# A change to a kernel

A Trainium2 kernel in raw Bass. Each change is traced through the code before it is run; then its result is given, and at the end why.

## The inputs

From the reference program:

~~~python
D_MODEL = 1024
BATCH = 1
SEQ = 256
DEPTH = 2
HEAD_DIM = 64
N_HEAD_SLOTS = D_MODEL // HEAD_DIM
MIX_WIDTH = N_HEAD_SLOTS * HEAD_DIM
HEADS_PER_MIXER = N_HEAD_SLOTS // 2
KV_HEADS = 2
GROUP = HEADS_PER_MIXER // KV_HEADS
HQ = HEADS_PER_MIXER * HEAD_DIM
KVW = KV_HEADS * HEAD_DIM
Q_BLOCK = 128
NSA_CMP_LEN = 32
NSA_CMP_STRIDE = 16
NSA_SEL_LEN = 64
NSA_SEL_TOP = 8
NSA_WINDOW = 512
NSA_FORCE = 1e4
SWA_WINDOW = 128
MOBA_BLOCK = 256
MOBA_TOP = 3
MOBA_Q_CHUNK = 32
REL_BUCKETS = 32
REL_MAX_DIST = 128
D_FF = ((8 * D_MODEL // 3 + 255) // 256) * 256
RMS_EPS = 1e-6
NEG = -1e30
AB_WIDTH = HQ + 6 * KVW + 3 * HEADS_PER_MIXER + HQ + 2 * KVW
CD_WIDTH = HQ + 2 * KVW + 3 * HQ
N_EVEN = (DEPTH + 1) // 2
N_ODD = DEPTH // 2
DEPTH_2 = 1
MIX_WIDTH_2 = D_MODEL
ATTN_WIDTH = MIX_WIDTH_2 // 2
N_Q_HEADS = ATTN_WIDTH // HEAD_DIM
N_KV_HEADS = 2
KV_WIDTH = N_KV_HEADS * HEAD_DIM
TOK_WIDTH = MIX_WIDTH_2 - ATTN_WIDTH
N_TOK_HEADS = TOK_WIDTH // HEAD_DIM
CHUNK = 128
def setup_inputs(seed=0):
    out = dict(first_inputs(seed))
    for name, value in second_inputs(seed + 1).items():
        if name != "x":
            out[name + "_2"] = value
    return out
def setup_inputs(seed=0):
    import zlib
    import numpy as np
    out = dict(_drawn_inputs(seed))
    spreads = {}
    factors = {'swa_sinks': 8.0,
     'b_ada_2': 5.744,
     'g_norm1_2': 5.083,
     'g_q_2': 8.0,
     'g_k_2': 8.0,
     'g_tok_v_2': 8.0,
     'b_s_2': 8.0,
     'g_attn_out_2': 7.397,
     'g_tok_out_2': 7.247,
     'g_norm2_2': 5.274,
     'b_conv_2': 8.0}
    for name, (base, spread) in spreads.items():
        noise = np.random.default_rng([zlib.crc32(name.encode()), seed]).standard_normal(out[name].shape)
        drawn = base * np.exp(spread * noise) if base else spread * noise
        out[name] = __import__('jax').numpy.asarray(drawn.astype(out[name].dtype))
    for name, factor in factors.items():
        out[name] = (out[name] * factor).astype(out[name].dtype)
    return out
~~~

## The kernel

This version passes the check below. Parts that the changes do not touch are left out, as marked.

~~~python
import math
from contextlib import ExitStack
import numpy as np
import concourse.bass as bass
from concourse import mybir
F32 = mybir.dt.float32
F32R = mybir.dt.float32r
ALU = mybir.AluOpType
ACT = mybir.ActivationFunctionType
AX = mybir.AxisListType.X
P = 128
D = 1024
KT = D // P
S = 256
QT = S // P
HD = 64
H = 8
G = 2
FF = 2816
FT = FF // P
REL = 32
NCMP, CLEN, CSTR = 15, 32, 16
EPS = 1e-6
BIG = 1e30
UW = 1024
COPIES = 16
RING = 6
MW = 3 * D
MC = MW // 2
AB_UNITS, CD_UNITS, SB_UNITS = 24, 27, 24
FFN_UNITS = 3 * FT
BASE = {}
# ... lines 33 to 37 left out
N_UNITS = _p
CONST = {}
# ... lines 40 to 45 left out
CONST_COLS = _c
EARLY = {}
# ... lines 48 to 51 left out
EARLY_COLS = _c
PARAM = {}
# ... lines 54 to 59 left out
PARAM_COLS = _c
def rel_bucket(dist):
    n = np.maximum(dist, 0)
    nf = np.maximum(n, 1).astype(np.float32)
    large = 16 + (np.log(nf / np.float32(16)) / np.float32(math.log(8.0)) * np.float32(16)).astype(np.int32)
    return np.where(n < 16, n, np.minimum(large, 31))
# ... lines 66 to 68 left out
    def put(name, a, to=c, where=CONST):
        at, n = where[name]
        a = np.asarray(a, np.float32).reshape(a.shape[0], -1)
        assert a.shape[1] == n, name
        to[:a.shape[0], at:at + n] = a
# ... lines 74 to 120 left out
class Count:
    def __init__(self, sem):
        self.sem, self.n, self.i, self.per = sem, 0, None, 0
    def inc(self, ins):
        ins.then_inc(self.sem, 1)
        self.n += 1
        return ins
    def now(self):
        return self.n if self.i is None else self.i * self.per + self.n
    def enter(self, i, per):
        self.i, self.per, self.first = i, per, self.n
    def leave(self, turns):
        assert self.n - self.first == self.per, (self.n - self.first, self.per)
        self.n = self.first + turns * self.per
        self.i = None
def build_program(nc, A):
    with ExitStack() as ctx:
        def sb(name, shape, dt=F32):
            return ctx.enter_context(nc.sbuf_tensor(name, shape, dt))
        def sem(name):
            return ctx.enter_context(nc.semaphore(name))
# ... lines 142 to 159 left out
        tt = otok[:, :, :].rearrange("p q (k s) -> p (q k) s", s=S)
        sn = sb("sn", [P, 2, 512])
        pr = sb("pr", [P, 2, 512])
        pt = sb("pt", [P, 2, 512])
        sq = sb("sq", [P, 2, 512])
        lnms = sb("lnms", [P, S])
        rstd = sb("rstd", [P, S])
# ... lines 167 to 189 left out
        bank = [ctx.enter_context(nc.psum_tensor(f"bank{i}", [P, 512], F32)) for i in range(8)]
        def const(name, rows=P):
            at, n = CONST[name]
            return con[0:rows, at:at + n]
        def param(name, rows=P):
            at, n = PARAM[name]
            return par[0:rows, at:at + n]
        def early_const(name, rows=P):
            at, n = EARLY[name]
            return early[0:rows, at:at + n]
        ident, ones = const("ident"), const("ones")
# ... lines 201 to 228 left out
        sq_ready = sem("sq_ready")
        sq_used = sem("sq_used")
        pair_ready = sem("pair_ready")
# ... lines 232 to 296 left out
        NORMS = ["A0", "B0", "A1", "B1", "A2", "B2", "A3", "B3", "A4", "A5", "A6"]
        MISC = ["table", "bc", "mod0a", "cmpk", "kcT", "cmpv", "vrep", "mod0g", "cscore", "gates", "gatesT", "cpt0",
# ... lines 299 to 302 left out
        NPROJ = {"ab": 16, "cd": 18, "sb": 14}
        VALUES = {"ab": (range(13, 16), 0), "cd": (range(13, 18), 3), "sb": (range(5, 10), 8)}
        ATT = {"ab": [(0, 5, 2, 0, 0), (8, 5, 3, 1, 0), (16, 9, 4, 2, 8)], "cd": [(24, 0, 4, 0, 0)],
               "sb": [(32, 0, 4, 0, None)]}
        gates_f = sq[0:24, 0, S:2 * S]
        MIX_ORDER = (2, 3, 0, 1)
        def mix_src(b):
            if b < 2:
                return sn[:, b, :]
            return proj[:, 5 + 2 * (b - 2):7 + 2 * (b - 2), :].rearrange("p a s -> p (a s)")
        def slot_of(a):
            return 0 if 24 <= a < 32 else a % 2
        def slot_freed(a):
            return a if 24 <= a < 32 else a - 1
        def proj_bank(phase, e):
            last = NPROJ[phase] - e
            return bank[4 + e % 2] if last > 2 else bank[4 - last]
# ... lines 320 to 325 left out
        def mod_jobs(m):
            return [(m, k, n * MC, MC) for k in range(KT) for n in range(2)]
        JOBS = ([(0, k, n * D, D) for n in range(2) for k in range(KT)] + [(0, k, 2 * D, D) for k in range(KT)]
                + mod_jobs(1) + mod_jobs(2) + mod_jobs(3) + mod_jobs(4) + mod_jobs(5))
        JOBS_AT_START = 2 * KT
        JOBS_END = [JOBS_AT_START + KT + 2 * KT * m for m in range(6)]
        assert JOBS_END[-1] == len(JOBS)
        SHARED_JOBS = range(4, 11)
        def jobs_done(phase, e):
            if phase == "ab":
                return JOBS_AT_START + min(KT, e + 1) + min(SHARED_JOBS[0], max(0, e - 9))
            at = JOBS_END[2 if phase == "cd" else 4]
            n = NPROJ[phase]
            if phase == "cd":
                return at + min(10, (e * 5 + 5) // 8)
            return at + min(n // 2, (e + 1) // 2) if e < 100 else at + min(16, n // 2 + (e - 99))
        start_slots = ([acc0[:, 2 * D:3 * D], sn[:, :, :].rearrange("p a b -> p (a b)"),
                        pr[:, :, :].rearrange("p a b -> p (a b)")]
                       + [modbuf[:, :, :].rearrange("p a b -> p (a b)")[:, n * D:(n + 1) * D] for n in range(3)]
                       + [otok[:, q, :] for q in range(QT)]
                       + [vt[:, :, :, :].rearrange("p q a b -> p (q a b)")[:, 0:D]])
        SLOTS = len(start_slots)
        def job_value(q):
            return 16 * ((q - JOBS_AT_START) // 2 + 1)
        def job_buffer(q):
            width = JOBS[q][3]
            if q < JOBS_AT_START:
                return start_slots[q % SLOTS], start_full[q % SLOTS], 16 * (q // SLOTS + 1)
            return modbuf[:, q % 2, 0:width], mod_full[q % 2], job_value(q)
        mod_src = [A["mod_w"][m] for m in range(4)] + [A["w_ada"][:, 0:MW], A["w_ada"][:, MW:2 * MW]]
        def cls(p):
            return p % 3, p // 3 + 1
        def wait_unit(eng, p):
            c, n = cls(p)
            eng.wait_ge(unit_used[c], n)
        Y_UNIT = {"ab": BASE["ab"] + 16, "cd": BASE["cd"] + 18, "sb": BASE["sb"] + 14}
        FIDX = {"f0": 0, "f1": 1, "f2": 2}
        def wait_y(eng, phase, b):
            if phase in Y_UNIT:
                wait_unit(eng, Y_UNIT[phase] + 2 * b + 1)
            elif b < 3:
                eng.wait_ge(y_ready, 3 * FIDX[phase] + b + 1)
            else:
                wait_unit(eng, BASE[phase] + 3 * FT - 1)
        def bcast(ap, shape):
            return ap.broadcast_to(shape)
        def add_pairs(eng, tensor_tensor, norm):
            n = NORMS.index(norm)
            for b in range(4):
                eng.wait_ge(sq_ready, 4 * n + b + 1)
                tensor_tensor(sq[:, b % 2, 0:S], sq[:, b % 2, 0:S], sq[:, b % 2, S:2 * S],
                              ALU.add).then_inc(pair_ready, 1)
        def do_job(eng, ops, q):
            m, k, col, width = JOBS[q]
            src, landed, value = job_buffer(q)
            eng.wait_ge(landed, value)
            dst = acc0[:, col:col + width]
            cc = cvec[:, 0, :] if m < 4 else csil[:, :]
            if q >= 1:
                eng.wait_ge(mod_used, q)
            if k == 0:
                ops.tensor_scalar(dst, src, cc[:, 0:1], None, ALU.mult).then_inc(mod_used, 1)
            else:
                ops.scalar_tensor_tensor(out=dst, in0=src, scalar=cc[:, k:k + 1], in1=dst,
                                         op0=ALU.mult, op1=ALU.add).then_inc(mod_used, 1)
        block = ctx.enter_context(nc.Block())
        @block.sync
        def _(sp):
            def load_unit(p, b=None, i=None):
                if p >= N_UNITS and i is None:
                    return
                c, n = cls(p)
                slot = p % RING
                if i is None:
                    if p >= RING:
                        sp.wait_ge(lo_ready[c], n - 2)
                    src = A["weights"][p]
                else:
                    sp.wait_ge(lo_ready[c], i * 2 + (n - 2))
                    src = A["weights"][bass.ds(i * RING + p, 1)].rearrange("o p n -> (o p) n")
                sp.dma_start(raw[:, slot, :], src).then_inc(raw_full[slot], 16)
            def load_job(q):
                m, k, col, width = JOBS[q]
                depth = SLOTS if q < JOBS_AT_START else 2
                if q >= depth:
                    sp.wait_ge(mod_used, q - depth + 1)
                dst, landed, _ = job_buffer(q)
                sp.dma_start(dst, mod_src[m][k * P:(k + 1) * P, col:col + width]).then_inc(landed, 16)
# ... lines 414 to 452 left out
            def ffn(base, m):
                def step(t, i=None, jobs=False):
# ... lines 455 to 460 left out
                    if jobs:
# ... lines 462 to 464 left out
                        src = mod_src[m][bass.ds(i * P, P), n * MC:(n + 1) * MC]
                        sp.dma_start(modbuf[:, q % 2, :], src).then_inc(mod_full[q % 2], 16)
                step(0)
                step(1)
# ... lines 469 to 473 left out
            def jobs_between(phase, e, done):
                up = (jobs_done(phase, e) if e < NPROJ[phase] else done if e < NPROJ[phase] + 2 else
                      JOBS_END[5] if phase == "sb" else min(done + 2, JOBS_END[3]))
                for q in range(done, up):
                    load_job(q)
                return up
# ... lines 480 to 492 left out
            for b in range(4):
                sp.wait_ge(out_ready, b + 1)
                sp.dma_start(A["out"][:, 2 * b:2 * b + 2, :], tt[:, 2 * b:2 * b + 2, :]).then_inc(out_stored, 16)
            sp.wait_ge(out_stored, 64)
        @block.gpsimd
        def _(pool):
            def split_low(b, par_=None, i=None):
                slot = 3 * (b % 2) + 2
                n = b + 1
                pool.wait_ge(hi_ready[2], n if i is None else i * 2 + n)
                nc.gpsimd.tensor_tensor(wL[:, slot, :], raw[:, slot, :], wH[:, slot, :].bitcast(F32),
                                        ALU.subtract).then_inc(lo_ready[2], 1)
            nc.gpsimd.memset(strips[:, :, :], 0.0).then_inc(cw_zero, 1)
            nc.gpsimd.memset(epst[:, :], EPS).then_inc(eps_ready, 1)
            def plain(first, last):
                for b in range(first, last):
                    split_low(b)
            def looped(b0):
                with pool.Fori(0, 8) as i:
                    split_low(b0, i=i)
                    split_low(b0 + 1, i=i)
            def zero_acc1():
                nc.gpsimd.memset(acc1, 0.0).then_inc(acc_zero, 1)
            def pairs(norm):
                add_pairs(pool, nc.gpsimd.tensor_tensor, norm)
            f0, cd, f1, sb0, f2 = (BASE[f] // 3 for f in ("f0", "cd", "f1", "sb", "f2"))
            pairs("A0")
            plain(0, 6)
            for n in SHARED_JOBS:
                q = JOBS_END[0] + n
                _, _, col, width = JOBS[q]
                pool.wait_ge(job_scaled, 2 * (n - SHARED_JOBS[0] + 1))
                pool.wait_ge(mod_used, q)
                acc = acc0[:, col:col + width]
                nc.gpsimd.tensor_tensor(acc, acc, modbuf[:, q % 2, :], ALU.add).then_inc(mod_used, 1)
            plain(6, f0 + 1)
            pairs("A1")
            wait_y(pool, "ab", 3)
            zero_acc1()
            plain(f0 + 1, f0 + 3)
# ... lines 533 to 536 left out
            pairs("A3")
            wait_y(pool, "cd", 3)
            zero_acc1()
            plain(f1 + 1, f1 + 3)
# ... lines 541 to 550 left out
        def _(act):
            chain = Count(act_done)
            def link(ins):
                chain.inc(ins)
                act.wait_ge(chain.sem, chain.now())
            class Cursor:
                at = 0
            hi = Cursor()
            def split_high(p, i=None):
                c, n = cls(p)
                slot = p % RING
                if i is None:
                    act.wait_ge(raw_full[slot], 16 * (p // RING + 1))
                    if p >= RING:
                        act.wait_ge(unit_used[c], n - 2)
                else:
                    act.wait_ge(raw_full[slot], i * 16 + 16 * (p // RING + 1))
                    act.wait_ge(unit_used[c], i * 2 + (n - 2))
                nc.scalar.activation(wH[:, slot, :], raw[:, slot, :], ACT.Copy).then_inc(hi_ready[c], 1)
            def split_upto(n):
                while hi.at < min(n, N_UNITS):
                    split_high(hi.at)
                    hi.at += 1
            def norm_rstd(n):
                act.wait_ge(sq_used, 4 * n + 4)
                link(nc.scalar.activation(lnms[:, :], bank[6][:, 0:S], ACT.Ln, bias=epst[:, 0:1], scale=1.0 / D))
                nc.scalar.activation(rstd[:, :], lnms[:, :], ACT.Exp, scale=-0.5).then_inc(rstd_ready, 1)
            def squares(n, ready, src):
                for b in range(4):
                    ready(b)
                    if 4 * n + b >= 2:
                        act.wait_ge(sq_used, 4 * n + b - 1)
                    nc.scalar.activation(sq[:, b % 2, :], src(b), ACT.Square).then_inc(sq_ready, 1)
            def norm_a(a, split_first=False):
                n = NORMS.index(f"A{a}")
                squares(n, lambda b: act.wait_ge(x_landed, 16) if a == 0 else act.wait_ge(x_ready, 4 * a - 4 + b + 1),
                        lambda b: xfl[:, b * 512:(b + 1) * 512])
                norm_rstd(n)
                if split_first:
                    split_upto(2)
                if a < 6:
                    for b in range(4):
                        act.wait_ge(hf_ready, 4 * a + b + 1)
                        if b == 0:
                            act.wait_ge(misc_taken, misc[f"mod{a}a"] + 1)
                        for k in range(2 * b, 2 * b + 2):
                            last = nc.scalar.activation(hH[:, k, :], tt[:, k, :], ACT.Identity,
                                                        bias=mv[:, a, k:k + 1])
                        last.then_inc(hH_ready, 1)
            def norm_b(i, phase):
                n = NORMS.index(f"B{i}")
                squares(n, lambda b: wait_y(act, phase, b), lambda b: bank[b][:, :])
                norm_rstd(n)
            def take_proj(phase, e, dst, scale=1.0, func=ACT.Copy):
                wait_unit(act, BASE[phase] + e)
                nc.scalar.activation(dst, proj_bank(phase, e)[:, 0:S], func, scale=scale).then_inc(proj_done, 1)
            def take_value(phase, e, func=ACT.Copy):
                tiles, first = VALUES[phase]
                n = first + e - tiles[0]
                if e - tiles[0] >= 2:
                    act.wait_ge(v_turned, n - 1)
                take_proj(phase, e, sq[:, n % 2, 0:S], func=func)
            def exp_rows(a, buf, src_banks=None):
                act.wait_ge(neg_ready, a + 1)
                if src_banks is None:
                    cuts = ((0, P), (P, 3 * P))
                else:
                    cuts = ((0, S), (S, 2 * S))
                for q, (lo, up) in enumerate(cuts):
                    src = sn[:, buf, lo:up] if src_banks is None else src_banks[:, lo:up]
                    last = nc.scalar.activation(pr[:, buf, lo:up], src, ACT.Exp, bias=nm[:, a, q:q + 1],
                                                scale=-1.0, accum_out=sm[:, a, q:q + 1])
                last.then_inc(prob_ready, 1)
            def oT_high(o0, n=4):
                for b in range(n):
                    act.wait_ge(oT_psum, o0 + b + 1)
                    nc.scalar.activation(hHf[:, b * 512:(b + 1) * 512], bank[4 + b % 2][:, :],
                                         ACT.Copy).then_inc(oTH_ready, 1)
            def ffn(phase, norm):
                base = BASE[phase]
                g0 = TILE0[phase]
                def step(t, i=None):
                    def at(n, per):
                        return n if i is None else i * per + n
# ... lines 635 to 643 left out
                    else:
# ... lines 645 to 650 left out
                        act.wait_ge(conv_ready, at(t + 1, 2))
                        nc.scalar.activation(sn[:, t % 2, 0:S], pr[:, t % 2, 0:S], ACT.Silu).then_inc(silu_ready, 1)
                    act.wait_ge(af_ready, at(g0 + t + 1, 2))
                    if t >= 2:
# ... lines 655 to 677 left out
            for e in range(16):
                split_upto(min(e + 5, 27))
                if e == 12:
                    act.wait_ge(cmp_sub, 1)
                    nc.scalar.activation(pr[:, 0, 0:S], sn[:, 0, 0:S], ACT.Exp, scale=-1.0).then_inc(cmp_exp, 1)
                if e == 15:
                    act.wait_ge(misc_psum, misc["cpt1"] + 1)
# ... lines 685 to 695 left out
            def scale_half(n, half):
                q = JOBS_END[0] + n
                _, k, col, width = JOBS[q]
                src, landed, value = job_buffer(q)
                cols = slice(half * width // 2, (half + 1) * width // 2)
                act.wait_ge(landed, value)
                nc.scalar.activation(src[:, cols], src[:, cols], ACT.Copy,
                                     scale=cvec[:, 0, k:k + 1]).then_inc(job_scaled, 1)
# ... lines 704 to 731 left out
            for h in range(H + 1):
# ... lines 733 to 735 left out
                if h < H:
                    act.wait_ge(zabs_ready, h + 1)
                    link(nc.scalar.activation(stick_sp[h % 2], stick_sp[h % 2], ACT.Exp, scale=-1.0))
                    nc.scalar.activation(stick_sp[h % 2], stick_sp[h % 2], ACT.Ln,
                                         bias=ones[:, 0:1]).then_inc(zlog_ready, 1)
                if h >= 1:
                    act.wait_ge(fw_ready, h)
# ... lines 743 to 753 left out
            for e in range(14):
                split_upto(min(base + e + 5, end + 3))
                if e < 5:
                    take_proj("sb", e, proj[:, e, :])
                    act.wait_ge(proj_done, PROJ0["sb"] + e + 1)
                    nc.scalar.activation(tt[:, e, :], proj[:, e, :], ACT.Square).then_inc(qk_sq, 1)
                elif e == 5:
                    take_value("sb", e)
                    act.wait_ge(qk_ms, 5)
                    for n, src in enumerate((bank[2][:, :], bank[3][:, :], bank[6][:, 0:S])):
                        dst = qk_rs[n]
                        link(nc.scalar.activation(dst, src, ACT.Ln, bias=epst[:, 0:1], scale=1.0 / HD))
                        nc.scalar.activation(dst, dst, ACT.Exp, scale=-0.5).then_inc(qk_rstd, 1)
                elif e < 10:
                    take_value("sb", e, func=ACT.Gelu_apprx_tanh)
                else:
                    if e == 13:
                        nc.scalar.preload_act_table_set("natural_log_exp_and_others")
                        act.wait_ge(tokv_ms, 1)
                        link(nc.scalar.activation(small[:, 16:32], small[:, 0:16], ACT.Ln, bias=epst[:, 0:1],
                                                  scale=1.0 / HD))
                        nc.scalar.activation(small[:, 32:48], small[:, 16:32], ACT.Exp, scale=-0.5
                                             ).then_inc(tokv_rstd, 1)
                        exp_rows(32, 0, bank[4])
                        exp_rows(33, 1, bank[5])
                    take_proj("sb", e, proj[:, e - 5, :], func=ACT.Gelu_apprx_tanh)
            nc.scalar.preload_act_table_set("natural_log_exp_and_others")
            for a in range(34, 40):
                if a >= 34:
                    act.wait_ge(pt_psum, a - 1)
                exp_rows(a, a % 2, bank[4 + a % 2])
            act.wait_ge(tokms, 1)
            link(nc.scalar.activation(lnms[:, :], bank[2][:, 0:S], ACT.Ln, bias=epst[:, 0:1], scale=1.0 / 512))
            nc.scalar.activation(rstd[:, :], lnms[:, :], ACT.Exp, scale=-0.5).then_inc(tokrstd, 1)
            def mix_high(n):
                b = MIX_ORDER[n]
                act.wait_ge(mixf_ready, n + 1)
                nc.scalar.activation(hHf[:, b * 512:(b + 1) * 512], mix_src(b), ACT.Copy).then_inc(mixH_ready, 1)
            mix_high(0)
            mix_high(1)
            act.wait_ge(otok_ready, 3)
            for q in range(QT):
                link(nc.scalar.activation(sn[:, q, :], otok[:, q, 0:512], ACT.Square,
                                          accum_out=small[:, 48 + q:49 + q]))
            link(nc.scalar.activation(small[:, 50:52], small[:, 48:50], ACT.Ln, bias=epst[:, 0:1], scale=1.0 / 512))
# ... lines 799 to 807 left out
        def _(dve):
            chain = Count(dve_done)
            def link(ins):
                chain.inc(ins)
                dve.wait_ge(chain.sem, chain.now())
            class Cursor:
                at = 0
                job = 0
            lo = Cursor()
            V = nc.vector
            def split_low(p, i=None):
                c, n = cls(p)
                slot = p % RING
                dve.wait_ge(hi_ready[c], n if i is None else i * 2 + n)
                V.tensor_tensor(wL[:, slot, :], raw[:, slot, :], wH[:, slot, :].bitcast(F32),
                                ALU.subtract).then_inc(lo_ready[c], 1)
            def split_upto(n):
                while lo.at < min(n, N_UNITS):
                    if lo.at % 3 != 2:
                        split_low(lo.at)
                    lo.at += 1
            def jobs_upto(n):
                while lo.job < n:
                    do_job(dve, V, lo.job)
                    lo.job += 1
            def take(name):
                dve.wait_ge(misc_psum, misc[name] + 1)
            def taken(ins):
                ins.then_inc(misc_taken, 1)
            def mod_vector(m, name, lo_=0, up=24):
                take(name)
                taken(V.tensor_tensor(mv[:, m, lo_:up], bank[7][:, lo_:up], modb[:, m, lo_:up], ALU.add))
                dve.wait_ge(misc_taken, misc[name] + 1)
                if lo_ == 0:
                    w = normw[:, 2 * m if m < 4 else 8 + (m - 4), :]
                    link(V.scalar_tensor_tensor(out=sc1[:, m, :], in0=mv[:, m, KT:2 * KT], scalar=1.0, in1=w,
                                                op0=ALU.add, op1=ALU.mult))
                if up == 24:
                    if m < 4:
                        link(V.tensor_tensor(gw1[:, m, :], mv[:, m, 2 * KT:24], normw[:, 2 * m + 1, :], ALU.mult))
                    else:
                        link(V.tensor_copy(gw1[:, m, :], mv[:, m, 2 * KT:24]))
            def norm_a(a):
                n = NORMS.index(f"A{a}")
                scale = sc1[:, a, :] if a < 6 else normw[:, 10, :]
                if 1 <= a < 6:
                    mod_vector(a, f"mod{a}a", 0, 16)
                dve.wait_ge(rstd_ready, n + 1)
                def lower(b):
                    dve.wait_ge(hH_ready, 4 * a + b + 1)
                    for k in range(2 * b, 2 * b + 2):
                        last = V.scalar_tensor_tensor(out=hL[:, k, :], in0=tt[:, k, :], scalar=mv[:, a, k:k + 1],
                                                      in1=hH[:, k, :].bitcast(F32), op0=ALU.add, op1=ALU.subtract)
                    last.then_inc(h_ready, 1)
                for b in range(4):
                    for k in range(2 * b, 2 * b + 2):
                        last = V.scalar_tensor_tensor(out=tt[:, k, :], in0=x[:, k, :], scalar=scale[:, k:k + 1],
                                                      in1=rstd[:, :], op0=ALU.mult, op1=ALU.mult)
                    last.then_inc(hf_ready if a < 6 else out_ready, 1)
                    if a < 6 and b >= 1:
                        lower(b - 1)
                if a < 6:
                    lower(3)
                if 1 <= a < 6:
                    mod_vector(a, f"mod{a}g", 16, 24)
            def norm_b(i, m):
                add_pairs(dve, V.tensor_tensor, f"B{i}")
                dve.wait_ge(rstd_ready, NORMS.index(f"B{i}") + 1)
                for b in range(4):
                    link(V.tensor_tensor(tt[:, 2 * b:2 * b + 2, :],
                                         bank[b][:, :].rearrange("p (k s) -> p k s", k=2),
                                         bcast(rstd[:, :].unsqueeze(1), [P, 2, S]), ALU.mult))
                    for k in range(2 * b, 2 * b + 2):
                        last = V.scalar_tensor_tensor(out=x[:, k, :], in0=tt[:, k, :], scalar=gw1[:, m, k:k + 1],
                                                      in1=x[:, k, :], op0=ALU.mult, op1=ALU.add)
                    last.then_inc(x_ready, 1)
            def residual(phase, m):
                for b in range(4):
                    wait_y(dve, phase, b)
                    for k in range(2 * b, 2 * b + 2):
                        last = V.scalar_tensor_tensor(out=x[:, k, :], in0=bank[b][:, (k % 2) * S:(k % 2 + 1) * S],
                                                      scalar=gw1[:, m, k:k + 1], in1=x[:, k, :],
                                                      op0=ALU.mult, op1=ALU.add)
                    last.then_inc(x_ready, 1)
            def values(phase, e):
                tiles, first = VALUES[phase]
                if e - 1 in tiles:
                    col = e - 1 - tiles[0]
                    n = first + col
                    dve.wait_ge(v_turned, n + 1)
                    V.tensor_copy(vt[:, :, col, :], bank[n % 2][:, 0:S].rearrange("p (q n) -> p q n", q=QT)
                                  ).then_inc(v_ready, 1)
            def neg_scores(a, strip, first=3e38):
                dve.wait_ge(scores_psum, a + 1)
                if a >= 2:
                    dve.wait_ge(prob_ready, slot_freed(a))
                bk = bank[4 + slot_of(a)]
                V.tensor_tensor_reduce(sn[:, slot_of(a), 0:P], bk[:, 0:P], strips[:, strip, P:S], 1.0, first,
                                       ALU.add, ALU.min, nm[:, a, 0:1])
                V.tensor_tensor_reduce(sn[:, slot_of(a), P:3 * P], bk[:, P:3 * P], strips[:, strip, :], 1.0, first,
                                       ALU.add, ALU.min, nm[:, a, 1:2]).then_inc(neg_ready, 1)
            def take_pt(a, width=384):
                dve.wait_ge(pt_psum, a + 1)
                if a >= 2:
                    dve.wait_ge(pv_done, slot_freed(a))
                V.tensor_copy(pt[:, slot_of(a), 0:width], bank[6 + slot_of(a)][:, 0:width]).then_inc(pt_ready, 1)
            def row_factor(a0, gate):
                link(V.reciprocal(rg[:, :, :], sm[:, a0:a0 + H, :]))
                if gate is not None:
                    gates = gt[:, :, :].rearrange("p q (h j) -> p j h q", j=3)[:, gate]
                    link(V.tensor_tensor(rg[:, :, :], rg[:, :, :], gates, ALU.mult))
            def take_o(j, a0, col, signal=None):
                dve.wait_ge(pv_done, a0 + H)
                for q in range(QT):
                    dst = otok[:, q, col:col + 512].rearrange("p (h d) -> p h d", d=HD)
                    src = bank[2 * (j % 2) + q][:, :].rearrange("p (h d) -> p h d", d=HD)
                    ins = V.tensor_tensor(dst, src, bcast(rg[:, :, q:q + 1], [P, H, HD]), ALU.mult)
                    if q == QT - 1 and signal is not None:
                        ins.then_inc(signal, 1)
                    else:
                        link(ins)
            def add_o(j, part):
# ... lines 930 to 942 left out
                else:
                    V.tensor_tensor(dst, dst, tmp, ALU.add).then_inc(o_taken, 1)
                    dve.wait_ge(o_taken, j + 1)
            def oT_low(o0):
                for b in range(4):
                    dve.wait_ge(oTH_ready, o0 + b + 1)
                    V.tensor_tensor(hLf[:, b * 512:(b + 1) * 512], bank[4 + b % 2][:, :],
                                    hHf[:, b * 512:(b + 1) * 512].bitcast(F32), ALU.subtract).then_inc(oT_ready, 1)
            def ffn(phase, m):
                base = BASE[phase]
                g0 = TILE0[phase]
                def step(t, i=None, jobs=False):
                    def at(n, per):
                        return n if i is None else i * per + n
# ... lines 957 to 981 left out
                    if jobs:
# ... lines 983 to 988 left out
                        V.scalar_tensor_tensor(out=half, in0=modbuf[:, q % 2, :], scalar=cc[:, bass.ds(i, 1)],
                                               in1=half, op0=ALU.mult, op1=ALU.add).then_inc(mod_used, 1)
                step(0)
                step(1)
# ... lines 993 to 1028 left out
            def compressed_input(e, n):
                dve.wait_ge(proj_done, e + 1)
                base_ap = proj[:, e, :]
                win = bass.AP(base_ap.tensor, base_ap.offset, [list(base_ap.ap[0]), [1, CLEN], [CSTR, NCMP]])
                V.tensor_tensor(sn[:, n, :].rearrange("p (l n) -> p l n", n=16)[:, :, 0:NCMP], win,
                                bcast(param("pe").unsqueeze(2), [P, CLEN, NCMP]), ALU.add).then_inc(kpe_ready, 1)
            for e in range(16):
                split_upto(min(e + 5, 27))
# ... lines 1037 to 1118 left out
            V.tensor_tensor(sinkx[:, :, :], nm[:, 16:24, :], bcast(param("sinks").unsqueeze(2), [P, H, QT]),
                            ALU.add).then_inc(sink_in, 1)
            dve.wait_ge(sink_exp, 1)
            dve.wait_ge(prob_ready, 24)
# ... lines 1123 to 1145 left out
            def stick_in(h):
                dve.wait_ge(z_psum, h + 1)
                if h >= 2:
                    dve.wait_ge(fw_ready, h - 1)
                link(V.tensor_tensor(stick_z_buf[h % 2], bank[5][:, 0:384], mask, ALU.add))
                if h >= 2:
                    dve.wait_ge(suf_psum, h - 1)
                V.scalar_tensor_tensor(out=stick_sp[h % 2], in0=stick_z_buf[h % 2], scalar=-1.0,
                                       in1=stick_z_buf[h % 2], op0=ALU.mult, op1=ALU.max).then_inc(zabs_ready, 1)
            values("cd", 18)
            for s in range(H + 1):
# ... lines 1157 to 1160 left out
                if s >= 1:
# ... lines 1162 to 1165 left out
                    V.tensor_tensor(stick_w[h % 2], bank[7][:, 0:384], stick_z_buf[h % 2],
                                    ALU.add).then_inc(fw_ready, 1)
                    take_pt(24 + h)
                if s < H:
                    dve.wait_ge(zlog_ready, s + 1)
                    V.scalar_tensor_tensor(out=stick_sp[s % 2], in0=stick_z_buf[s % 2], scalar=0.0,
                                           in1=stick_sp[s % 2], op0=ALU.max, op1=ALU.add).then_inc(sp_ready, 1)
            dve.wait_ge(prob_ready, 32)
            row_factor(24, None)
# ... lines 1175 to 1189 left out
            def token_values():
                dve.wait_ge(tokv_rstd, 1)
                for q in range(QT):
                    v3 = vt[:, q, 1:5, :].rearrange("p a b -> p (a b)").rearrange("p (h d) -> p h d", d=HD)
                    link(V.tensor_tensor(v3, v3, bcast(small[:, 32 + 8 * q:40 + 8 * q].unsqueeze(2), [P, H, HD]),
                                         ALU.mult))
                    V.tensor_tensor(v3, v3, bcast(param("gtokv").unsqueeze(1), [P, H, HD]),
                                    ALU.mult).then_inc(tokv_ready, 1)
            def block_min(a):
                dve.wait_ge(scores_psum, a + 1)
                V.tensor_reduce(nm[:, a, :], bank[4 + a % 2][:, :].rearrange("p (q n) -> p q n", q=QT), AX,
                                ALU.min).then_inc(neg_ready, 1)
            link(V.tensor_scalar(qgain[:, 0:1], param("gqk")[:, 0:1], -0.125, None, ALU.mult))
            for e in range(14):
# ... lines 1204 to 1212 left out
                if e == 9:
                    for n, tiles in enumerate(qk_tiles):
# ... lines 1215 to 1220 left out
                        link(V.tensor_tensor(tiles, tiles, cos, ALU.mult))
                        V.tensor_tensor(tiles, tiles, rot, ALU.add).then_inc(qk_done, 1)
                if e == 11:
                    dve.wait_ge(v_ready, 13)
# ... lines 1225 to 1227 left out
                    V.tensor_reduce(small[:, 0:16], sn[:, :, :].rearrange("p q (h d) -> p (q h) d", d=HD), AX,
                                    ALU.add).then_inc(tokv_ms, 1)
                if e >= 12:
                    block_min(20 + e)
# ... lines 1232 to 1234 left out
            def token_mixed(t):
                dve.wait_ge(tok_psum, t + 1)
                u = proj[:, 5 + t, :]
                if t == 0:
                    dve.wait_ge(proj_done, PROJ0["sb"] + 14)
                bs = bcast(param("bs")[:, t * P:(t + 1) * P].unsqueeze(1), [P, QT, P])
                dst = sn[:, t % 2, 0:S]
                link(V.tensor_tensor(dst.rearrange("p (c n) -> p c n", c=QT),
                                     bank[2 + t % 2][:, 0:S].rearrange("p (c n) -> p c n", c=QT), bs, ALU.add))
                link(V.tensor_tensor(u, dst, u, ALU.mult))
                V.tensor_tensor(sq[:, t // 2, (t % 2) * S:(t % 2 + 1) * S], u, u, ALU.mult).then_inc(tok_ready, 1)
            for a in range(32, 40 + 1):
                if 34 <= a < 40:
# ... lines 1248 to 1262 left out
            def mix_low(n):
                b = MIX_ORDER[n]
                dve.wait_ge(mixH_ready, n + 1)
                V.tensor_tensor(hLf[:, b * 512:(b + 1) * 512], mix_src(b),
                                hHf[:, b * 512:(b + 1) * 512].bitcast(F32), ALU.subtract).then_inc(oT_ready, 1)
# ... lines 1268 to 1293 left out
        def _(pe):
            mm = nc.tensor.matmul
            def unit_ready(p, i=None):
                c, n = cls(p)
                pe.wait_ge(lo_ready[c], n if i is None else i * 2 + n)
            def three(out, lhs_h, lhs_l, rhs_h, rhs_l, start, stop):
                mm(out, lhs_h, rhs_h, start=start, stop=False, skip_group_check=True)
                mm(out, lhs_h, rhs_l, start=False, stop=False, skip_group_check=True)
                return mm(out, lhs_l, rhs_h, start=False, stop=stop, skip_group_check=True)
            def misc_free(name):
                if misc[name] > 0:
                    pe.wait_ge(misc_taken, misc[name])
            def sum_squares(n, fill=None):
                if n >= 1:
                    pe.wait_ge(rstd_ready, n)
                for b in range(4):
                    if b >= 1 and fill is not None:
                        fill(b)
                    pe.wait_ge(pair_ready, 4 * n + b + 1)
                    mm(bank[6][:, 0:S], ones, sq[:, b % 2, 0:S], start=(b == 0), stop=(b == 3),
                       skip_group_check=True).then_inc(sq_used, 1)
            def mod_columns(cols, acc):
                for j in cols:
                    last = mm(bank[7][:, j:j + P], acc[:, j * P:(j + 1) * P], ones, start=True, stop=True,
                              skip_group_check=True)
                return last
            def mod_sum(name, cols, acc):
                misc_free(name)
                mod_columns(cols, acc).then_inc(misc_psum, 1)
            def project(phase, e, first_h=None):
                p = BASE[phase] + e
                if e >= 2:
                    pe.wait_ge(proj_done, PROJ0[phase] + e - 1)
                unit_ready(p)
                slot = p % RING
# ... lines 1329 to 1331 left out
                for k in range(KT):
                    if first_h is not None and k % 2 == 0:
                        pe.wait_ge(h_ready, first_h + k // 2 + 1)
                    last = three(out, H3[:, k], L3[:, k], hH[:, k], hL[:, k], k == 0, k == KT - 1)
                last.then_inc(unit_used[p % 3], 1)
            def turn_values(phase, e):
                tiles, first = VALUES[phase]
                if e - 1 in tiles:
                    n = first + e - 1 - tiles[0]
                    pe.wait_ge(proj_done, PROJ0[phase] + e)
                    if n - first >= 2:
                        pe.wait_ge(v_ready, n - 1)
                    for q in range(QT):
                        last = nc.tensor.transpose(bank[n % 2][:, q * P:(q + 1) * P],
                                                   sq[:, n % 2, q * P:(q + 1) * P], ident)
                    last.then_inc(v_turned, 1)
            def y_unit(phase, m, p, extra=()):
# ... lines 1349 to 1362 left out
            def keep_clock(bk, n):
                for _ in range(n):
                    mm(bk[:, 384:512], ident, ones, start=True, stop=True, skip_group_check=True)
            def transposes(a, cuts):
                pe.wait_ge(prob_ready, a + 1)
                if a >= 2:
                    pe.wait_ge(pt_ready, slot_freed(a))
                for n in range(cuts):
                    last = nc.tensor.transpose(bank[6 + slot_of(a)][:, n * P:(n + 1) * P], pr[:, slot_of(a), n * P:(n + 1) * P],
                                               ident)
                last.then_inc(pt_psum, 1)
            def pv(a, h, j, vcol):
                pe.wait_ge(pt_ready, a + 1)
                g = h // 4
                v = [vt[:, kt, vcol, g * HD:(g + 1) * HD] for kt in range(QT)]
                o = [bank[2 * (j % 2) + q][:, h * HD:(h + 1) * HD] for q in range(QT)]
                w = pt[:, slot_of(a), :]
                mm(o[0], w[:, 0:P], v[0], start=True, stop=True, skip_group_check=True)
                mm(o[1], w[:, P:2 * P], v[0], start=True, stop=False, skip_group_check=True)
                mm(o[1], w[:, 2 * P:3 * P], v[1], start=False, stop=True, skip_group_check=True).then_inc(pv_done, 1)
            def turn_otok(o0, phase_n, tiles=8):
                pe.wait_ge(otok_ready, phase_n)
                for b in range(tiles // 2):
                    if b >= 2:
                        pe.wait_ge(oT_ready, o0 + b - 1)
                    for n in range(2):
                        for q in range(QT):
                            f = 2 * b + n
                            last = nc.tensor.transpose(bank[4 + b % 2][:, n * S + q * P:n * S + (q + 1) * P],
                                                       otok[:, q, f * P:(f + 1) * P], ident)
                    last.then_inc(oT_psum, 1)
            def norm_sums(name):
                sum_squares(NORMS.index(name))
            def norm_sums_with(name, m, acc):
                pe.wait_ge(mod_used, JOBS_END[m])
                misc_free(f"mod{m}a")
                mod_columns(range(10), acc)
                def between(b):
                    last = mod_columns(range(8 + 2 * b, 10 + 2 * b), acc)
                    if b == 3:
                        last.then_inc(misc_psum, 1)
                sum_squares(NORMS.index(name), between)
                mod_sum(f"mod{m}g", range(16, 24), acc)
            def ffn(phase, a):
                base = BASE[phase]
                g0 = TILE0[phase]
                def gate_up(t, i=None, first=False):
                    def at(n, per):
                        return n if i is None else i * per + n
# ... lines 1412 to 1432 left out
                def down(t, i=None):
                    p = base + 3 * t + 2
                    unit_ready(p, i)
                    pe.wait_ge(aL_ready, g0 + t + 1 if i is None else i * 2 + (g0 + t + 1))
                    slot = p % RING
                    for m in range(KT):
                        out = bank[m // 2][:, (m % 2) * S:(m % 2 + 1) * S]
                        last = three(out, wH[:, slot, m * P:(m + 1) * P], wL[:, slot, m * P:(m + 1) * P],
                                     aH[:, t % 2, :], aL[:, t % 2, :], t == 0 and m % 2 == 0, t == FT - 1)
                        if t == FT - 1 and m in (1, 3, 5):
                            last.then_inc(y_ready, 1)
                    last.then_inc(unit_used[2], 1)
# ... lines 1445 to 1456 left out
            def scores(a, h, qtile, ktile):
                r = slice((h // 4) * HD, (h // 4 + 1) * HD)
                q, k = proj[r, qtile + h % 4, :], proj[r, ktile, :]
                bk = bank[4 + slot_of(a)]
                mm(bk[:, 0:P], q[:, 0:P], k[:, 0:P], start=True, stop=True, skip_group_check=True)
                mm(bk[:, P:3 * P], q[:, P:2 * P], k, start=True, stop=True,
                   skip_group_check=True).then_inc(scores_psum, 1)
# ... lines 1464 to 1481 left out
            def compress(name, n):
                pe.wait_ge(cw_landed, 32 * (n + 1))
                pe.wait_ge(kpe_ready, n + 1)
                misc_free(name)
                win = sn[:, n, :].rearrange("p (l n) -> p l n", n=16)
                for l in range(CLEN):
                    last = mm(bank[7][0:NCMP, 0:P], win[:, l, 0:NCMP], cw[:, :, l, :], start=(l == 0),
                              stop=(l == CLEN - 1))
                last.then_inc(misc_psum, 1)
# ... lines 1491 to 1582 left out
            def stick_z(h):
                r = slice((h % 2) * HD, (h % 2 + 1) * HD)
                q, k = proj[r, 5 + h // 2, :], proj[r, 9 + h // 2, :]
                bk = bank[5]
                if h >= 1:
                    pe.wait_ge(zabs_ready, h)
                mm(bk[:, 0:S], k[:, 0:P], q, start=True, stop=True, skip_group_check=True)
                mm(bk[:, S:3 * P], k[:, P:S], q[:, P:S], start=True, stop=True,
                   skip_group_check=True).then_inc(z_psum, 1)
# ... lines 1592 to 1601 left out
            def stick_suffix(h):
                pe.wait_ge(sp_ready, h + 1)
                if h >= 1:
                    pe.wait_ge(fw_ready, h)
                bk, w = bank[7], stick_sp[h % 2]
                mm(bk[:, S:3 * P], const("tri"), w[:, S:3 * P], start=True, stop=True, skip_group_check=True)
                mm(bk[:, 0:S], const("tri"), w[:, 0:S], start=True, stop=False, skip_group_check=True)
                mm(bk[:, P:S], const("neg1"), w[:, S:3 * P], start=False, stop=True,
                   skip_group_check=True).then_inc(suf_psum, 1)
            def stick_out(h):
                pe.wait_ge(w_ready, h + 1)
                v = [vt[:, kt, 1 + h // 2, (h % 2) * HD:(h % 2 + 1) * HD] for kt in range(QT)]
                o = [bank[2 + q][:, h * HD:(h + 1) * HD] for q in range(QT)]
                w = stick_w[h % 2]
                mm(o[0], w[:, 0:P], v[0], start=True, stop=True, skip_group_check=True)
                mm(o[1], w[:, P:S], v[0], start=True, stop=False, skip_group_check=True)
                mm(o[1], w[:, S:3 * P], v[1], start=False, stop=True, skip_group_check=True).then_inc(stick_pv, 1)
# ... lines 1619 to 1642 left out
            def block_scores(h):
                a = 32 + h
                r = slice((h // 4) * HD, (h // 4 + 1) * HD)
                q, k = proj[r, h % 4, :], proj[r, 4, :]
                mm(bank[4 + a % 2][:, 0:S], q[:, 0:P], k, start=True, stop=True, skip_group_check=True)
                mm(bank[4 + a % 2][:, S:2 * S], q[:, P:S], k, start=True, stop=True,
                   skip_group_check=True).then_inc(scores_psum, 1)
# ... lines 1650 to 1723 left out
def kernel(**inputs):
# ... lines 1725 to 1730 left out
    def columns(at, w, cols):
        for n in range(len(cols) // P):
            sel = w[:, cols[n * P:(n + 1) * P]]
            units[at + n] = sel.reshape(KT, P, P).transpose(1, 0, 2).reshape(P, UW)
        return at + len(cols) // P
# ... lines 1736 to 1768 left out
    def tiles(v):
        return v.reshape(-1, P).T
    params = np.zeros((P, PARAM_COLS), np.float32)
    def put(name, v, rows=P, at=0):
        c0 = PARAM[name][0] + at
        params[:rows, c0:c0 + v.shape[1]] = v
# ... lines 1775 to 1785 left out
    put("gqk", np.tile(a["g_q_2"][0], 2)[:, None])
    put("gqk", np.tile(a["g_k_2"][0], 2)[:, None], at=1)
    put("gtokv", np.tile(a["g_tok_v_2"], (P, 1)))
    put("sinks", np.tile(a["swa_sinks"], (P, 1)))
    put("pe", np.tile(a["nsa_cmp_pe"][0].T, (2, 1)))
# ... lines 1791 to 1815 left out
    aps = {n: nc.dram_tensor(f"in_{n}", v.shape, F32, kind="ExternalInput").ap() for n, v in arrays.items()}
    aps["table"] = nc.dram_tensor("bias_table", (COPIES, 16, 512), F32, kind="Internal").ap()
    aps["out"] = nc.dram_tensor("out_dram", (P, KT, S), F32, kind="ExternalOutput").ap()
# ... lines 1819 to 1823 left out
~~~

## The check

Each version is built for the chip and then run in the instruction-level simulator with its race detector on. The run must end, and the outputs must be finite and agree with the reference within bounds. A version can fail by a data race, a semaphore race, a deadlock, NaN or inf, wrong values, a read of memory that it has not written, or a refusal by the build. The simulator fills memory that was never written with NaN and refuses most reads of bytes that still belong to an earlier tile.

## Change 1, to the kernel above

~~~diff
--- before.py
+++ after.py
@@ -369,12 +369,16 @@
                 wait_unit(eng, BASE[phase] + 3 * FT - 1)
         def bcast(ap, shape):
             return ap.broadcast_to(shape)
-        def add_pairs(eng, tensor_tensor, norm):
+        def squares_buffer(n, b):
+            return pr[:, b - 2, :] if NORMS[n][0] == "B" and b >= 2 else sq[:, b % 2, :]
+        def add_pairs(eng, tensor_tensor, norm, chunks=range(4)):
             n = NORMS.index(norm)
-            for b in range(4):
+            for b in chunks:
+                buf = squares_buffer(n, b)
                 eng.wait_ge(sq_ready, 4 * n + b + 1)
-                tensor_tensor(sq[:, b % 2, 0:S], sq[:, b % 2, 0:S], sq[:, b % 2, S:2 * S],
-                              ALU.add).then_inc(pair_ready, 1)
+                if b == 3:
+                    eng.wait_ge(pair_ready, 4 * n + 3)
+                tensor_tensor(buf[:, 0:S], buf[:, 0:S], buf[:, S:2 * S], ALU.add).then_inc(pair_ready, 1)
         def do_job(eng, ops, q):
             m, k, col, width = JOBS[q]
             src, landed, value = job_buffer(q)
@@ -514,7 +518,7 @@
             def zero_acc1():
                 nc.gpsimd.memset(acc1, 0.0).then_inc(acc_zero, 1)
             def pairs(norm):
-                add_pairs(pool, nc.gpsimd.tensor_tensor, norm)
+                add_pairs(pool, nc.gpsimd.tensor_tensor, norm, range(4 if norm == "A0" else 3))
             f0, cd, f1, sb0, f2 = (BASE[f] // 3 for f in ("f0", "cd", "f1", "sb", "f2"))
             pairs("A0")
             plain(0, 6)
@@ -578,9 +582,11 @@
             def squares(n, ready, src):
                 for b in range(4):
                     ready(b)
-                    if 4 * n + b >= 2:
+                    if NORMS[n][0] == "B":
+                        act.wait_ge(sq_used, 4 * n)
+                    elif 4 * n + b >= 2:
                         act.wait_ge(sq_used, 4 * n + b - 1)
-                    nc.scalar.activation(sq[:, b % 2, :], src(b), ACT.Square).then_inc(sq_ready, 1)
+                    nc.scalar.activation(squares_buffer(n, b), src(b), ACT.Square).then_inc(sq_ready, 1)
             def norm_a(a, split_first=False):
                 n = NORMS.index(f"A{a}")
                 squares(n, lambda b: act.wait_ge(x_landed, 16) if a == 0 else act.wait_ge(x_ready, 4 * a - 4 + b + 1),
@@ -769,13 +775,13 @@
                 else:
                     if e == 13:
                         nc.scalar.preload_act_table_set("natural_log_exp_and_others")
+                        exp_rows(32, 0, bank[4])
+                        exp_rows(33, 1, bank[5])
                         act.wait_ge(tokv_ms, 1)
                         link(nc.scalar.activation(small[:, 16:32], small[:, 0:16], ACT.Ln, bias=epst[:, 0:1],
                                                   scale=1.0 / HD))
                         nc.scalar.activation(small[:, 32:48], small[:, 16:32], ACT.Exp, scale=-0.5
                                              ).then_inc(tokv_rstd, 1)
-                        exp_rows(32, 0, bank[4])
-                        exp_rows(33, 1, bank[5])
                     take_proj("sb", e, proj[:, e - 5, :], func=ACT.Gelu_apprx_tanh)
             nc.scalar.preload_act_table_set("natural_log_exp_and_others")
             for a in range(34, 40):
@@ -850,6 +856,8 @@
             def norm_a(a):
                 n = NORMS.index(f"A{a}")
                 scale = sc1[:, a, :] if a < 6 else normw[:, 10, :]
+                if a > 0:
+                    add_pairs(dve, V.tensor_tensor, f"A{a}", (3,))
                 if 1 <= a < 6:
                     mod_vector(a, f"mod{a}a", 0, 16)
                 dve.wait_ge(rstd_ready, n + 1)
@@ -873,10 +881,16 @@
             def norm_b(i, m):
                 add_pairs(dve, V.tensor_tensor, f"B{i}")
                 dve.wait_ge(rstd_ready, NORMS.index(f"B{i}") + 1)
+                first = chain.n
+                def scaled(b):
+                    chain.inc(V.tensor_tensor(tt[:, 2 * b:2 * b + 2, :],
+                                              bank[b][:, :].rearrange("p (k s) -> p k s", k=2),
+                                              bcast(rstd[:, :].unsqueeze(1), [P, 2, S]), ALU.mult))
+                scaled(0)
                 for b in range(4):
-                    link(V.tensor_tensor(tt[:, 2 * b:2 * b + 2, :],
-                                         bank[b][:, :].rearrange("p (k s) -> p k s", k=2),
-                                         bcast(rstd[:, :].unsqueeze(1), [P, 2, S]), ALU.mult))
+                    if b < 3:
+                        scaled(b + 1)
+                    dve.wait_ge(chain.sem, first + b + 1)
                     for k in range(2 * b, 2 * b + 2):
                         last = V.scalar_tensor_tensor(out=x[:, k, :], in0=tt[:, k, :], scalar=gw1[:, m, k:k + 1],
                                                       in1=x[:, k, :], op0=ALU.mult, op1=ALU.add)
@@ -1310,7 +1324,7 @@
                     if b >= 1 and fill is not None:
                         fill(b)
                     pe.wait_ge(pair_ready, 4 * n + b + 1)
-                    mm(bank[6][:, 0:S], ones, sq[:, b % 2, 0:S], start=(b == 0), stop=(b == 3),
+                    mm(bank[6][:, 0:S], ones, squares_buffer(n, b)[:, 0:S], start=(b == 0), stop=(b == 3),
                        skip_group_check=True).then_inc(sq_used, 1)
             def mod_columns(cols, acc):
                 for j in cols:
~~~

### Trace

1. The hunks in order.
   - `squares_buffer(n, b)`: "B" norms use `pr[:, 0/1, :]` for b = 2, 3. All other chunks use `sq[:, b % 2, :]`. `add_pairs` takes `chunks` and waits `pair_ready >= 4n+3` at b = 3.
   - GpSimd `pairs`: chunks 0..3 for A0, 0..2 for the other A norms.
   - ScalarE `squares`: "B" norms wait `sq_used >= 4n`, and the target is `squares_buffer`.
   - ScalarE at sb e == 13: `exp_rows(32)` and `exp_rows(33)` move ahead of the `tokv_ms` wait and the `tokv_rstd` work.
   - VectorE `norm_a`: chunk 3 is added there for a > 0, ahead of `mod_vector`.
   - VectorE `norm_b`: the tt scaling runs one chunk ahead, with explicit waits on `chain.sem`.
   - TensorE `sum_squares` reads `squares_buffer(n, b)[:, 0:S]`.

2. Counts of `pair_ready`. A0 (n=0): GpSimd makes 1..4. B0 (n=1): VectorE makes 5..8. A1 (n=2): GpSimd makes 9, 10, 11 and VectorE makes 12 after `eng.wait_ge(pair_ready, 4 * n + 3)`, which is 11. A6 (n=10): GpSimd 41..43, VectorE 44. Could VectorE's increment arrive before GpSimd's third and let TensorE's wait for 11 pass on the wrong one? The wait for 11 precedes the add, so 12 cannot come first.
   Between norms, GpSimd's 37 for A5 needs `sq_ready >= 37`. That square needs x_ready, which VectorE raises after its own 36 from A4. Each value therefore has one possible maker.

3. The sq slots in an A norm. For n=2, ScalarE writes b=0 after `sq_used >= 7`, b=1 after 8, b=2 after 9 and b=3 after 10. B0 used sq[0] at chunk 0 (sq_used 5) and sq[1] at chunk 1 (6), so 7 and 8 cover both. Chunk 3 overwrites sq[1] after chunk 1 of A1 was consumed at 10. VectorE touches it only after `sq_ready >= 12`, and TensorE after `pair_ready >= 12`. For A4, A5, A6 (n = 8, 9, 10) the last `sum_squares` matmul on sq[1] before A5's b=1 is A4's chunk 3, and the wait is 36, exactly that matmul.

4. The four buffers of a B norm. For B0, ScalarE waits `sq_used >= 4`; for B1 (n=3) it waits 12; for B3 (n=7), 28. All earlier square matmuls are complete. The four squares then go to sq[0], sq[1], pr[0], pr[1], none reused inside the norm, so dropping the finer waits loses nothing. VectorE waits sq_ready 4n+1..4n+4 and adds in place in the same buffers; TensorE reads the same function's slice. The operands remain F32 in SBUF with 256 columns, the form used before.

5. Is pr free when a B norm squares into it? At B0 and B2 the write at b=2 follows `wait_y`, unit Y_UNIT+5. Attention's `transposes` read pr on TensorE ahead of the probabilities product, otok, and its transposition, all of which feed the y units; the increment of unit_used on TensorE's matmul covers those reads. At B1 and B3 the b=2 write follows `y_ready >= 3*FIDX+3`, raised in `down(21)` after `aL_ready` for the last tile. The convolution result in pr[:, t%2], which feeds Silu and then that tile, is `f2`'s; `f0` and `f1`, ahead of B1 and B3, do not use pr. The middle of `step` is left out.

6. What follows in pr? TensorE's reads of pr[0], pr[1] raise sq_used to 4n+4, `norm_rstd` waits for that, and VectorE waits `rstd_ready` before continuing. The FFN convolution's later pr writes and ScalarE's own exponentials come after. Printed readers of pr all follow a fresh write (`exp_rows`, the cmp Exp, the convolution). An unseen reader of older contents cannot be excluded from the printed lines.

7. The pipelined `norm_b`. Take `first` = c. `scaled(0)` gives c+1. At b=0, `scaled(1)` gives c+2, the wait is c+1, and x chunks 0, 1 read tt 0, 1. At b=2, `scaled(3)` gives c+4 with the wait at c+3. At b=3 there is no scale and the wait is c+4. All increments come from VectorE, a strict FIFO by the Trainium skill's PSUM page, so value c+b+1 means scale b is complete. That closes the same-engine read-after-write that the VectorE page warns DRAIN does not cover. A later `link` uses `chain.now()`, and `chain.inc` kept n correct.
   Early reads of bank b+1: `rstd_ready` follows four squares, each behind `wait_y`, so every bank is complete. ScalarE's reads of those banks are also past, so no two engines meet in a bank.

8. Can VectorE's new chunk 3 form a cycle? For A1 it needs sq_ready 12, hence sq_used 10, hence TensorE's chunks 0, 1 and GpSimd's 9, 10. In `norm_sums_with` TensorE first needs `mod_used >= JOBS_END[m]` and `misc_free(mod a)`. The old `norm_a` began with `mod_vector`, which waits on misc_psum behind those same conditions, so VectorE already had to reach this point first.
   `between(3)` raises misc_psum before TensorE waits for pair 4n+4. VectorE supplies chunk 3 before taking the mod vector, and `mod_sum(g)` comes after both. No cycle in the printed lines.

9. Does VectorE do work before `norm_a` that needs this norm's sum? `split_first` places ScalarE's `split_upto(2)` behind `norm_rstd`. If VectorE splits those units before its norm_a, a VectorE chunk 3 would hang. The parameter's purpose fits A0, and A0 stays wholly on GpSimd by `range(4 if norm == "A0" else 3)` and `if a > 0`. The calls for later norms are left out.

10. GpSimd leaves A1's pairs earlier, after chunk 2. `zero_acc1` then has `wait_y(pool, "ab", 3)`. Chunk 2 of A1 needs `x_ready >= 3`, behind all B0 squares and rstd, and scaled(3) was issued before that x chunk. The remaining VectorE work is the x update from tt, gw1 and x. acc1's storage is left out; those operands are live values across the phase, so an overlap is implausible but not visible.

11. The moved `exp_rows`. ScalarE at e == 13 now waits neg_ready 33 and 34 before raising tokv_rstd. VectorE makes 33 at e=12 and 34 at e=13 through `block_min(20 + e)`, and raises tokv_ms at e=11. Would VectorE wait for tokv_rstd before `block_min(33)`? `token_values` holds that wait, and its call is left out. The printed loop has block_min as the guarded work of e >= 12; a call at e=13 or after the loop would follow block_min(33), and only a call at e=12 would cycle.
   VectorE's 33 and 34 follow tokv_ms in its program, so the old order also had to reach them before `take_proj(13)`.

12. Memory of the moved work. exp_rows reads bank 4 and bank 5, nm and writes pr and sm; the token statistic uses small[0:48]. They are disjoint. Projections 12 and 13 use bank[2] and bank[3] by `bank[4 - last]`, so they do not overwrite the scores. Ln and Exp stay behind the same table preload. TensorE's transposes(32) may start sooner, into bank 6, whose ScalarE read at e == 5 precedes on the same engine that raises prob_ready.

13. Weighing. Semaphore values have unique makers, buffers are reached through matching names, and the VectorE pipeline is closed by its chain waits. The riskiest new access is ScalarE writing squares into pr, closed by `ready(b)` with `wait_y`. The remaining risk is a hang, if unseen VectorE code waits for tokv_rstd before block_min(33) or for a post-norm split before norm_a. The printed lines point to a version that should pass.

Verdict before the run: it passes the check (chance of passing: 84 in 100).

### Result

The version passed the check.

## Why change 1 passed

A near version deadlocked:

~~~text
DeadlockException: Deadlock detected!
simulate(): machine quiescent with 23 timeline(s) still parked — deadlock:
  core 0 I-2346: parked on SemWait { wait: SyncWait { sync_type: semaphore, id: 110, ant_name: Some("hi_ready0"), wait_mode: sem_ge_imm, wait_value: Some(1), wait_reg: None }, receive_overhead_ns: 7 }
  core 0 I-3941: parked on SemWait { wait: SyncWait { sync_type: semaphore, id: 142, ant_name: Some("pair_ready"), wait_mode: sem_ge_imm, wait_value: Some(4), wait_reg: None }, receive_overhead_ns: 29 }
[cut]
~~~

From that version to this one:

~~~diff
--- before.py
+++ after.py
@@ -519,5 +519,5 @@
                 nc.gpsimd.memset(acc1, 0.0).then_inc(acc_zero, 1)
             def pairs(norm):
-                add_pairs(pool, nc.gpsimd.tensor_tensor, norm, range(3))
+                add_pairs(pool, nc.gpsimd.tensor_tensor, norm, range(4 if norm == "A0" else 3))
             f0, cd, f1, sb0, f2 = (BASE[f] // 3 for f in ("f0", "cd", "f1", "sb", "f2"))
             pairs("A0")
~~~

Each norm needs four `pair_ready` increments, and for A1 to A6 they are now split between two engines, so every chunk must have exactly one maker. The norm most easily left short is A0. VectorE adds chunk 3 only under `if a > 0`, so GpSimd has to add all four chunks of A0, and `range(4 if norm == "A0" else 3)` makes it do so.

The near version had `range(3)` there. GpSimd raised `pair_ready` to 3, and no engine added A0's chunk 3. Only `sum_squares` waits for 4 (`4 * n + b + 1` with n = 0, b = 3), so I-3941, parked on `pair_ready` at 4, is TensorE. `sq_used` then stops at 3. ScalarE's `norm_rstd(0)` needs 4, and by `split_first` its `split_upto(2)` comes after that. `hi_ready0` therefore never reaches 1, and I-2346 is likely VectorE's `split_low(0)`.

That second wait also shows why the chunk likely could not simply move to VectorE's `norm_a(0)`: VectorE was already parked on a unit split that depends on the missing sum (that variant not run). For the later A norms GpSimd adds chunks 0 to 2 (the B norms stay wholly on VectorE). VectorE adds chunk 3 behind `eng.wait_ge(pair_ready, 4 * n + 3)`, which keeps the shared count in order.

The deciding rule, that a wait needs enough increments before it, comes from the code and the message.

On a chip. No chip run of this version is shown, and a pass in the simulator leaves that open.

The trace in hindsight. The forecast was right. Steps 2 and 9 decided it: step 2 recounts as A0 making 1 to 4, A1 making 9 to 12 and A6 making 41 to 44, and step 9 names the `range(4 if norm == "A0" else 3)` line with `if a > 0`.

Step 11 is false in "only a call at e=12 would cycle": a `token_values` call at e=11 after `tokv_ms`, or at e=13 ahead of `block_min(33)`, would also cycle.

Steps 5, 6, 8, 9, 10 and 11 rested partly on left-out lines. The pass settles, for the simulator, the doubts about cycles, older pr contents, acc1 and where `tokv_rstd` is awaited. The near run supports step 9's conditional, since `hi_ready0` was the parked wait.

To carry over. When the chunks of a counted handoff are divided between two engines, list the maker of every chunk for every norm, the first included, and check what that maker waits on before it reaches the chunk.
